# A change to a kernel

A Trainium2 kernel in raw Bass. Each change is traced through the code before it is run; then its result is given, and at the end why.

## The inputs

From the reference program:

~~~python
D_MODEL = 1024
BATCH = 1
SEQ = 512
DEPTH = 1
D_MIX = D_MODEL
D_ATT = D_MIX // 2
D_HYENA = D_MIX - D_ATT
DIFF_HEAD_DIM = 64
V_HEAD_DIM = 2 * DIFF_HEAD_DIM
N_DIFF_HEADS = D_ATT // V_HEAD_DIM
N_HYENA_GROUPS = 8
HYENA_GROUP_DIM = D_HYENA // N_HYENA_GROUPS
D_IN = 3 * D_ATT + 3 * D_HYENA
HYENA_SHORT_CONV = 3
HYENA_EMB_DIM = 33
HYENA_FILTER_ORDER = 64
HYENA_DECAY_TARGET = 1e-2
HYENA_FAST_DECAY = 0.3
HYENA_SLOW_DECAY = 1.5
D_FF = 2816
REL_BUCKETS = 32
REL_MAX_DIST = 128
Q_BLOCK = 128
RMS_EPS = 1e-6
kernel_name = "hymba_diffattn_hyena_macaron_encoder"
F32 = jnp.float32
_drawn_inputs = setup_inputs
def setup_inputs(seed: int = 0) -> dict:
    key = jax.random.key(seed)
    ks = iter(jax.random.split(key, 48))
    def nrm(shape, scale):
        return jax.random.normal(next(ks), shape, F32) * scale
    def gain(shape):
        return 1.0 + nrm(shape, 0.02)
    D, L, FO, E = D_MODEL, DEPTH, HYENA_FILTER_ORDER, HYENA_EMB_DIM
    return {
        "x": nrm((BATCH, SEQ, D), 1.0),
        "rel_bias": nrm((REL_BUCKETS, N_DIFF_HEADS), 0.2),
        "ffn1_norm": gain((L, D)),
        "ffn1_w_gate": nrm((L, D, D_FF), D ** -0.5),
        "ffn1_w_up": nrm((L, D, D_FF), D ** -0.5),
        "ffn1_w_down": nrm((L, D_FF, D), D_FF ** -0.5),
        "mix_norm": gain((L, D)),
        "w_in": nrm((L, D, D_IN), D ** -0.5),
        "lambda_q1": nrm((L, DIFF_HEAD_DIM), 0.1),
        "lambda_k1": nrm((L, DIFF_HEAD_DIM), 0.1),
        "lambda_q2": nrm((L, DIFF_HEAD_DIM), 0.1),
        "lambda_k2": nrm((L, DIFF_HEAD_DIM), 0.1),
        "diff_subln": gain((L, V_HEAD_DIM)),
        "hy_conv_w": nrm((L, HYENA_SHORT_CONV, 3 * D_HYENA), HYENA_SHORT_CONV ** -0.5),
        "hy_conv_b": nrm((L, 3 * D_HYENA), 0.02),
        "hy_f_w1": nrm((L, E, FO), E ** -0.5),
        "hy_f_b1": nrm((L, FO), 0.02),
        "hy_f_w2": nrm((L, FO, FO), FO ** -0.5),
        "hy_f_b2": nrm((L, FO), 0.02),
        "hy_f_w3": nrm((L, FO, FO), FO ** -0.5),
        "hy_f_b3": nrm((L, FO), 0.02),
        "hy_f_w4": nrm((L, FO, 2 * D_HYENA), FO ** -0.5),
        "hy_f_freq": gain((L, FO)),
        "hy_bias": nrm((L, D_HYENA), 1.0),
        "hy_out_norm": gain((L, D_HYENA)),
        "w_out": nrm((L, D_MIX, D), D_MIX ** -0.5),
        "ffn2_norm": gain((L, D)),
        "ffn2_w_gate": nrm((L, D, D_FF), D ** -0.5),
        "ffn2_w_up": nrm((L, D, D_FF), D ** -0.5),
        "ffn2_w_down": nrm((L, D_FF, D), D_FF ** -0.5),
        "final_norm": gain((D,)),
    }
def setup_inputs(seed=0):
    import zlib
    import numpy as np
    out = dict(_drawn_inputs(seed))
    spreads = {}
    factors = {'ffn1_norm': 4.617,
     'lambda_k1': 8.0,
     'lambda_q2': 8.0,
     'diff_subln': 7.276,
     'hy_conv_b': 2.856,
     'hy_f_b1': 3.487,
     'hy_f_b2': 3.319,
     'hy_f_b3': 2.706,
     'hy_f_freq': 5.004,
     'hy_out_norm': 5.692,
     'ffn2_norm': 8.0,
     'final_norm': 2.777}
    for name, (base, spread) in spreads.items():
        noise = np.random.default_rng([zlib.crc32(name.encode()), seed]).standard_normal(out[name].shape)
        drawn = base * np.exp(spread * noise) if base else spread * noise
        out[name] = __import__('jax').numpy.asarray(drawn.astype(out[name].dtype))
    for name, factor in factors.items():
        out[name] = (out[name] * factor).astype(out[name].dtype)
    return out
~~~

## The kernel

This version passes the check below. Parts that the changes do not touch are left out, as marked.

~~~python
from contextlib import ExitStack
import math
import numpy as np
import concourse.bass as bass
from concourse import mybir
F32 = mybir.dt.float32
F32R = mybir.dt.float32r
ALU = mybir.AluOpType
ACT = mybir.ActivationFunctionType
AX = mybir.AxisListType
P = 128
D = 1024
S = 512
FF = 2816
KD = D // P
NF = FF // P
NT = S // P
HEADS = 4
# ... lines 19 to 23 left out
FO = 64
# ... lines 25 to 30 left out
SPLIT = 2
N_FF1 = 0
N_DOWN1 = N_FF1 + 2 * NF
N_MIX = N_DOWN1 + 3 * KD
N_OUT = N_MIX + 6 * HEADS
N_FF2 = N_OUT + KD
N_DOWN2 = N_FF2 + 2 * NF
# ... lines 38 to 44 stand in the diff
FQ = S // 2
FORWARD_BANKS = [(0, 1, 4, 5), (6, 7, 3, 2)]
LONG_BANKS = (0, 1, 4, 5)
COLS = {}
_at = 0
for _name, _n in (("ffn1_norm", KD), ("mix_norm", KD), ("ffn2_norm", KD), ("final_norm", KD),
                  ("conv_w", 36), ("conv_b", 12), ("hy_bias", NG), ("hy_out_norm", NG),
                  ("subln", 1)):
    COLS[_name] = _at
    _at += _n
NCOLS = _at
# ... lines 56 to 58 left out
def build(nc, a, out):
    ctx = ExitStack()
    with ctx:
        def sem(name):
            return ctx.enter_context(nc.semaphore(name))
# ... lines 64 to 66 left out
        def place(name, shape, dt=F32, at=None):
            size = 4 * int(np.prod(shape[1:]))
            if at is None:
                at = top[0]
                top[0] += (size + 31) // 32 * 32
            t = nc.alloc_sbuf_tensor_at(name, shape, dt, offset=at)
            return t, at
        resid, _ = place("resid", [P, KD, S])
        x_hi, x_hi_at = place("x_hi", [P, KD, S], F32R)
        x_lo, x_lo_at = place("x_lo", [P, KD, S], F32R)
        raw, _ = place("raw", [P, RAW, 8, P])
        w_hi, _ = place("w_hi", [P, SPLIT, 8, P], F32R)
        w_lo, _ = place("w_lo", [P, SPLIT, 8, P], F32R)
        ident, _ = place("ident", [P, P])
        ones, _ = place("ones", [P, P])
        halves, _ = place("halves", [P, P])
        cols, _ = place("cols", [P, NCOLS])
        eps, _ = place("eps", [P, 1])
        rinv, _ = place("rinv", [P, S])
        ssq, _ = place("ssq", [P, S])
        lam_in, _ = place("lam_in", [P, 4, DK])
# ... lines 88 to 93 stand in the diff
        sin_t, _ = place("sin_t", [P, NT, FQ])
        cos_i, _ = place("cos_i", [P, 2, S])
        sin_i, _ = place("sin_i", [P, 2, S])
        act3, _ = place("act3", [FO, S])
        silu, silu_at = place("silu", [P, 2, S])
        mlp_u, tmp2_at = place("mlp_u", [FO, S])
        mlp_k, _ = place("mlp_k", [FO, S])
        _, vec_at = place("vec_room", [P, 2, S])
        hid_at = top[0]
        h_hi, _ = place("h_hi", [P, NF, S], F32R)
        h_lo, _ = place("h_lo", [P, NF, S], F32R)
# ... lines 105 to 108 left out
        hdiff, _ = place("hdiff", [P, NT, S])
        bias_w = S + 3 * P
        bias, bias_at = place("bias", [P, 2, bias_w])
        q_t, q_t_at = place("q_t", [P, S])
        k_t, k_t_at = place("k_t", [P, S])
        v_t, _ = place("v_t", [P, S])
        v_nat, _ = place("v_nat", [P, NT, P])
# ... lines 116 to 118 left out
        zpad, _ = place("zpad", [P, 3, 520])
        x0c, _ = place("x0c", [P, NG, S])
        vx, _ = place("vx", [P, NG, S])
        vx_nat, vx_nat_at = place("vx_nat", [P, NT, S])
        q_hi, _ = place("q_hi", [P, S], F32R)
        assert top[0] <= end
        q_lo, _ = place("q_lo", [P, S], F32R, at=q_t_at)
        k_lo, _ = place("k_lo", [P, S], F32R, at=k_t_at)
        sq, _ = place("sq", [P, 2, S], at=silu_at)
        logit, _ = place("logit", [P, 2, S], at=silu_at)
        prob, _ = place("prob", [P, 2, S], at=tmp2_at)
        conv, _ = place("conv", [P, 2, S], at=vec_at)
        vec, _ = place("vec", [HEADS, 2 * S], at=vec_at)
        decay, _ = place("decay", [P, NT, S], at=attn_at)
        decay_b, _ = place("decay_b", [P, S], at=attn_t_at)
        w4, _ = place("w4", [FO, 2 * D_HY], at=att_o_at)
        spec_p, _ = place("spec_p", [P, NT, S], at=attn_at)
        spec_q, _ = place("spec_q", [P, NT, S], at=attn_t_at)
        prod, _ = place("prod", [P, 8, S], at=hsum_at)
        sig, _ = place("sig", [P, 4, S], at=x_lo_at)
        even, _ = place("even", [P, 4, S], at=x_hi_at)
        row0, _ = place("row0", [1, 2, S], at=silu_at)
        hy_o, _ = place("hy_o", [P, NG, S], at=hsum_at + 4 * NT * S)
# ... lines 142 to 147 stand in the diff
        w2, _ = place("w2", [FO, FO], at=late_at + 4 * (S + FO))
        act_a, _ = place("act_a", [FO, 2, S], at=late_at + 4 * 2 * S)
        w3, _ = place("w3", [FO, FO], at=late_at + 4 * 4 * S)
        rel, _ = place("rel", [BUCKETS, HEADS], at=late_at + 4 * (4 * S + FO))
        onehot, _ = place("onehot", [BUCKETS, 2 * S], at=late_at + 4 * 5 * S)
        ma_hi, _ = place("ma_hi", [P, HEADS, S], F32R, at=q_t_at)
        ma_lo, _ = place("ma_lo", [P, HEADS, S], F32R, at=tmp2_at)
        mh_hi, _ = place("mh_hi", [P, NG, S], F32R, at=attn_at)
        mh_lo, _ = place("mh_lo", [P, NG, S], F32R, at=attn_t_at)
        squares, _ = place("squares", [P, HEADS, S], at=x_hi_at)
        squares_h, _ = place("squares_h", [P, NG, S], at=x_lo_at)
        x_fin, _ = place("x_fin", [P, KD, S], at=x_lo_at)
        o_nat, _ = place("o_nat", [P, NT, D], at=x_hi_at)
        rcol, _ = place("rcol", [P, 8], at=silu_at)
        bank = [ctx.enter_context(nc.psum_tensor(f"bank{i}", [P, S], F32)) for i in range(8)]
        vec_dram = nc.dram_tensor("vec_dram", [HEADS, 2 * S], F32, kind="Internal").ap()
        raw_landed = [sem(f"raw_landed{i}") for i in range(RAW)]
        w_hi_made, w_split, w_used = sem("w_hi_made"), sem("w_split"), sem("w_used")
        x_landed = [sem(f"x_landed{k}") for k in range(4)]
        gain_landed = sem("gain_landed")
        ident_landed, cols_landed, mlp_landed, lam_landed, dft_landed, late_landed, filt_landed = (
            sem(n) for n in ("ident_landed", "cols_landed", "mlp_landed", "lam_landed",
                             "dft_landed", "late_landed", "filt_landed"))
# ... lines 171 to 176 stand in the diff
        gate_scaled, gate_act, up_scaled, h_made, h_hi_made, h_split = (
            sem(n) for n in ("gate_scaled", "gate_act", "up_scaled", "h_made", "h_hi_made", "h_split"))
        mlp_sum, mlp_arg, mlp_act, vec_sum, vec_set = (
            sem(n) for n in ("mlp_sum", "mlp_arg", "mlp_act", "vec_sum", "vec_set"))
        lam_dot, lam_exp = sem("lam_dot"), sem("lam_exp")
        filt_sum, filt_read, filt_set = sem("filt_sum"), sem("filt_read"), sem("filt_set")
        qk_hi_made, qk_split = sem("qk_hi_made"), sem("qk_split")
        proj_read, score_sum, logit_set, max_set, prob_set, attn_set = (
            sem(n) for n in ("proj_read", "score_sum", "logit_set", "max_set", "prob_set", "attn_set"))
        v_turned, v_set, attn_turned, attn_t_set, pv_sum, att_o_set = (
            sem(n) for n in ("v_turned", "v_set", "attn_turned", "attn_t_set", "pv_sum", "att_o_set"))
        tap_set, conv_set, vx_set, vx_turned, vx_nat_set = (
            sem(n) for n in ("tap_set", "conv_set", "vx_set", "vx_turned", "vx_nat_set"))
        prod_set, prod_read, spec_q_set, pool_chain = (
            sem(n) for n in ("prod_set", "prod_read", "spec_q_set", "pool_chain"))
        kern_even, spec_even = sem("kern_even"), sem("spec_even")
        kern_sum, kern_set, dft_sum, spec_read, spec_set, long_sum, hy_o_set = (
            sem(n) for n in ("kern_sum", "kern_set", "dft_sum", "spec_read", "spec_set", "long_sum", "hy_o_set"))
        mix_wide = sem("mix_wide")
        mix_sq, mix_col_sum, mix_root, mix_inv, mix_spread, mix_scaled, mix_hi_made, mix_split = (
            sem(n) for n in ("mix_sq", "mix_col_sum", "mix_root", "mix_inv", "mix_spread", "mix_scaled",
                             "mix_hi_made", "mix_split"))
        fin_set, fin_turned, col_sum, col_root, rcol_set, out_even, out_odd = (
            sem(n) for n in ("fin_set", "fin_turned", "col_sum", "col_root", "rcol_set", "out_even", "out_odd"))
        dve_chain = sem("dve_chain")
        def wait(eng, s, count):
            if not (isinstance(count, int) and count <= 0):
                eng.wait_ge(s, count)
        def number(n0, stride=0, i=0):
            return n0 + i * stride if stride else n0
        def col(name, k=0):
            return cols[:, COLS[name] + k:COLS[name] + k + 1]
# ... lines 209 to 215 left out
        def _(sp):
            def load(src, kb, n0, stride=0, i=0):
                slot = n0 % RAW
                wait(sp, w_split, number(n0 - RAW + 1, stride, i))
                dst = raw[:, slot, 0:kb, :]
                if src.shape[1] != kb:
                    dst = dst.rearrange("p (k j) c -> p k (j c)", j=2)
                sp.dma_start(dst, src).then_inc(raw_landed[slot], 16)
            def others():
                sp.dma_start(z_t[:], a["c_z"]).then_inc(mlp_landed, 16)
                sp.dma_start(w1[:], a["hy_f_w1"][0]).then_inc(mlp_landed, 16)
                with nc.allow_non_contiguous_dma(reason="columns of constants"):
# ... lines 228 to 231 left out
                    for name, key in (("mix_norm", "mix_norm"), ("ffn2_norm", "ffn2_norm"),
# ... lines 233 to 235 left out
                        sp.dma_start(cols[:, COLS[name]:COLS[name] + src.shape[1]], src).then_inc(cols_landed, 16)
# ... lines 237 to 241 left out
                for k, name in enumerate(("lambda_q1", "lambda_k1", "lambda_q2", "lambda_k2")):
                    sp.dma_start(lam_in[:, k, :], a[name].to_broadcast([P, DK])).then_inc(lam_landed, 16)
# ... lines 244 to 249 left out
            def gate_up(wg, wu, n_first):
                g = wg.rearrange("(k p) f -> p k f", p=P)
                u = wu.rearrange("(k p) f -> p k f", p=P)
                def body(i):
# ... lines 254 to 262 stand in the diff
                w = wd.rearrange("(k p) d -> p k d", p=P)
                with sp.Fori(0, 2) as i:
                    for j in range(4):
# ... lines 266 to 272 stand in the diff
            w = a["w_in"][0].rearrange("(k p) f -> p k f", p=P)
            for h in range(HEADS):
                for m in range(6):
                    load(w[:, :, m * D_ATT + h * P:m * D_ATT + (h + 1) * P], KD, N_MIX + 6 * h + m)
            w = a["w_out"][0].rearrange("(k p) f -> p k f", p=P)
            for n, (part, pair) in enumerate(OUT_TILES):
                load(w[:, 4 * part:4 * part + 4, 2 * pair * P:2 * (pair + 1) * P], KD, N_OUT + n)
            gate_up(a["ffn2_w_gate"][0], a["ffn2_w_up"][0], N_FF2)
# ... lines 281 to 289 left out
        def _(pool):
            nc.gpsimd.memset(ones[:], 1.0).then_inc(consts_set, 1)
            nc.gpsimd.memset(eps[:], EPS).then_inc(consts_set, 1)
            nc.gpsimd.memset(halves[:], 0.0).then_inc(halves_zero, 1)
            pool.wait_ge(halves_zero, 1)
            nc.gpsimd.memset(halves[0:64, 0:64], 1.0).then_inc(consts_set, 1)
# ... lines 296 to 309 stand in the diff
            pool.wait_ge(vec_stored, 16)
            pool.wait_ge(w_used, N_MIX)
            nc.gpsimd.memset(zpad[:], 0.0).then_inc(pads_set, 1)
            for h in range(HEADS):
                wait(pool, logit_set, 2 * NT * (h - 1))
                toeplitz = bass.AP(vec_dram.tensor, vec_dram.offset + h * 2 * S, [[1, P], [1, bias_w]])
                pool.dma_start(bias[:, h % 2, :], toeplitz).then_inc(bias_landed[h % 2], 16)
# ... lines 317 to 322 left out
            for f in range(2):
# ... lines 324 to 333 left out
                if f == 0:
                    pool.wait_ge(prod_set, 2)
                    combine(row0[:, 1, :], prod[0:1, 1, :], prod[0:1, 3, :], ALU.subtract).then_inc(prod_read, 1)
                combine(spec_q[:, 2 * f, :], near, far, ALU.subtract)
# ... lines 338 to 344 left out
            squares(2)
            squares(3)
# ... lines 347 to 355 stand in the diff
                wait(act, w_used, number(n0 - SPLIT + 1, stride, i))
# ... lines 357 to 370 stand in the diff
                nc.scalar.activation(act3[:] if k == 2 else act_a[:, k, :], mlp_u[:], ACT.Sin).then_inc(mlp_act, 1)
            def gate_up(ffn, n_first, i, first=False, other=None):
                for b in range(2):
# ... lines 374 to 390 stand in the diff
                for j in range(4):
                    for c in range(3):
# ... lines 393 to 407 stand in the diff
                down(1, i)
            act.wait_ge(w_used, N_MIX)
# ... lines 410 to 412 left out
            def exps(h, qb):
                for c in range(2):
                    n = 2 * (NT * h + qb) + c
                    act.wait_ge(max_set, n + 1)
                    wait(act, attn_set, NT * h + qb)
                    nc.scalar.activation(prob[:, c, :], logit[:, c, :], ACT.Exp, bias=soft[:, c:c + 1],
                                         scale=-1.0, accum_out=soft[:, 2 + c:3 + c]).then_inc(prob_set, 1)
            def tap(h, m):
                act.wait_ge(proj_read, 6 * h + 3 + m + 1)
                if m:
                    wait(act, vx_set, h)
                dst = x0c[:, h, :] if m == 0 else conv[:, m - 1, :]
                nc.scalar.activation(dst, zpad[:, m, 1:S + 1], ACT.Identity, bias=col("conv_b", 4 * m + h),
                                     scale=col("conv_w", 12 + 4 * m + h)).then_inc(tap_set, 1)
# ... lines 427 to 430 left out
            def attended(h):
                for kt in range(NT):
                    act.wait_ge(attn_turned, NT * h + kt + 1)
                    nc.scalar.copy(attn_t[:, kt, :], bank[4 + kt % 2][:]).then_inc(attn_t_set, 1)
                act.wait_ge(pv_sum, h + 1)
                nc.scalar.copy(att_o[:, h, :].rearrange("p (t q) -> p t q", t=NT), back_to_front(bank[6][:])).then_inc(att_o_set, 1)
# ... lines 437 to 464 left out
            def mix_square(k):
                act.wait_ge(att_o_set if k < 4 else hy_o_set, k % 4 + 1)
                src, dst = (att_o, squares) if k < 4 else (hy_o, squares_h)
                nc.scalar.activation(dst[:, k % 4, :], src[:, k % 4, :], ACT.Square).then_inc(mix_sq, 1)
            def mix_rms(part):
# ... lines 470 to 472 left out
                nc.scalar.activation(mix_r[:, at:at + n], src, ACT.Sqrt, bias=eps[:],
                                     scale=1.0 / (64 if part == 2 else P)).then_inc(mix_root, 1)
# ... lines 475 to 479 left out
            def mix_hi(k):
                act.wait_ge(mix_scaled, k + 1)
                dst, gain = (ma_hi[:, k, :], col("subln")) if k < 4 else (mh_hi[:, k - 4, :], col("hy_out_norm", k - 4))
# ... lines 483 to 533 left out
            nc.scalar.activation(rcol[:, 0:NT], bank[7][:, 0:NT], ACT.Sqrt, bias=eps[:], scale=1.0 / D).then_inc(col_root, 1)
            act.wait_ge(rcol_set, 1)
            for t in range(NT):
                act.wait_ge(fin_turned, 2 * t + 1)
                nc.scalar.activation(o_nat[:, t, 0:4 * P], bank[2 * t][:], ACT.Copy, scale=rcol[:, 4 + t:5 + t]).then_inc(out_even, 1)
        @block.vector
        def _(dve):
# ... lines 541 to 545 left out
            def split(kb, n0, stride=0, i=0):
                slot, half = n0 % RAW, n0 % SPLIT
                dve.wait_ge(w_hi_made, number(n0 + 1, stride, i))
                nc.vector.tensor_tensor(w_lo[:, half, 0:kb, :], raw[:, slot, 0:kb, :],
                                        w_hi[:, half, 0:kb, :].bitcast(F32), ALU.subtract).then_inc(w_split, 1)
            def resid_add(s, j, stride=0, i=0):
                at = number(j, stride, i)
                per = PER_BLOCK[s]
                if s == 2:
                    dve.wait_ge(w_used, N_OUT + OUT_DONE[j // 2] + 1)
                    acc = bank[OUT_BANKS[j // 2][j % 2]][:]
                else:
                    dve.wait_ge(w_used, number(N_STAGE[s] + per * (j + 1), per * stride, i))
                    acc = bank[4 + j % 2][:]
                if s == 2:
                    ins = nc.vector.tensor_tensor(resid[:, at, :], resid[:, at, :], acc, ALU.add)
# ... lines 562 to 574 stand in the diff
                def turn(part):
                    link(nc.vector.scalar_tensor_tensor(mlp_u[:], mlp_k[:], -part, mlp_u[:], ALU.mult, ALU.add))
                def argument():
                    if k == 0:
                        dve.wait_ge(mlp_landed, 16 * 8)
                    dve.wait_ge(mlp_sum, k + 1)
                    link(nc.vector.tensor_scalar(mlp_u[:], bank[6][0:FO, :], mlp_c[:, k:k + 1], mlp_c[:, 3:4], ALU.add, ALU.mult))
                    link(nc.vector.tensor_scalar(mlp_k[:], mlp_u[:], 0.5 / math.pi, ROUND, ALU.mult, ALU.add))
                def turns():
                    link(nc.vector.tensor_scalar(mlp_k[:], mlp_k[:], ROUND, None, ALU.subtract))
                    turn(TWO_PI_PARTS[0])
                def rest():
                    turn(TWO_PI_PARTS[1])
                    turn(TWO_PI_PARTS[2])
                def clamp():
                    nc.vector.tensor_scalar(mlp_u[:], mlp_u[:], 3.1415925, -3.1415925, ALU.min, ALU.max).then_inc(mlp_arg, 1)
                return argument, turns, rest, clamp
            def gate_up(ffn, n_first, i, first=False, other=()):
                other = list(other) + [lambda: None] * 4
                for b in range(2):
# ... lines 595 to 603 stand in the diff
                    nc.vector.tensor_tensor(bank[b][:], bank[b][:], rinv[:], ALU.mult).then_inc(gate_scaled, 1)
                    if not early:
                        split(8, n + 2, 4, i)
# ... lines 607 to 613 stand in the diff
                    nc.vector.tensor_tensor(bank[2 + b][:], bank[2 + b][:], silu[:, b, :], ALU.mult).then_inc(h_made, 1)
                    dve.wait_ge(h_hi_made, number(f0 + 1, 2, i))
                    at = number(b, 2, i)
                    nc.vector.tensor_tensor(h_lo[:, at, :], bank[2 + b][:], h_hi[:, at, :].bitcast(F32),
                                            ALU.subtract).then_inc(h_split, 1)
                    other[2 * b + 1]()
            def down(s, i, last=False):
                for j in range(4):
                    for c in range(3):
                        if not (last and j == 3 and c == 2):
                            split(CHUNKS[(c + 1) % 3][1], N_STAGE[s] + 3 * j + c + 1, 12, i)
                    resid_add(s, j, 4, i)
                    if s < 3:
# ... lines 627 to 647 stand in the diff
            dve.wait_ge(lam_landed, 16 * 4)
# ... lines 649 to 655 stand in the diff
                down(1, i)
            def minus_lambda():
                dve.wait_ge(lam_exp, 1)
                link(nc.vector.tensor_tensor(lam[:, 4:5], lam[:, 3:4], lam[:, 2:3], ALU.subtract))
                link(nc.vector.tensor_scalar(lam[:, 5:6], lam[:, 4:5], LAMBDA_INIT, None, ALU.subtract))
            def project(h, m, dst):
                n = 6 * h + m
                dve.wait_ge(w_used, N_MIX + n + 1)
                src, r = bank[n % 2][:], rinv[:]
                if m == 0:
                    src, r = (x.rearrange("p (t q) -> p t q", t=NT) for x in (src, r))
                    dst = back_to_front(dst)
                nc.vector.tensor_tensor(dst, src, r, ALU.mult).then_inc(proj_read, 1)
            def split_qk(h, m):
                dve.wait_ge(qk_hi_made, 2 * h + m + 1)
                lo, src, hi = ((q_lo, q_t, q_hi), (k_lo, k_t, k_hi))[m]
                nc.vector.tensor_tensor(lo[:], src[:], hi[:].bitcast(F32), ALU.subtract).then_inc(qk_split, 1)
            def filters(t):
# ... lines 674 to 676 left out
                wait(dve, filt_set, 2 * t)
                nc.vector.tensor_tensor(hdiff[:, t, :], f, decay[:, t, :], ALU.mult).then_inc(filt_read, 1)
                nc.vector.tensor_tensor(back, b, decay_b[:] if t == 0 else decay[:, t, :], ALU.mult).then_inc(filt_read, 1)
                dve.wait_ge(filt_read, 2 * t + 2)
                nc.vector.tensor_tensor(hsum[:, t, :], hdiff[:, t, :], back, ALU.add).then_inc(filt_set, 1)
                nc.vector.tensor_tensor(hdiff[:, t, :], hdiff[:, t, :], back, ALU.subtract).then_inc(filt_set, 1)
# ... lines 683 to 705 left out
            def taps(h, m):
                dst = x0c[:, h, :] if m == 0 else conv[:, m - 1, :]
# ... lines 708 to 758 left out
            def mix_scale(k):
                dve.wait_ge(mix_spread, k + 1)
                dst = att_o[:, k, :] if k < 4 else hy_o[:, k - 4, :]
                nc.vector.scalar_tensor_tensor(dst, dst, (1.0 - LAMBDA_INIT) if k < 4 else 1.0, bank[MIX_BANK[k]][:],
                                               ALU.mult, ALU.mult).then_inc(mix_scaled, 1)
            def mix_lo(k):
                dve.wait_ge(mix_hi_made, k + 1)
                src, hi, lo, gain = ((att_o[:, k, :], ma_hi[:, k, :], ma_lo[:, k, :], col("subln")) if k < 4 else
# ... lines 767 to 778 left out
            def kernel_spectrum(k):
# ... lines 780 to 782 left out
                dst = kern_p if k < 2 else kern_q
# ... lines 784 to 808 left out
            def mult(dst, x, y):
                return nc.vector.tensor_tensor(dst, x, y, ALU.mult)
            for f in range(2):
# ... lines 812 to 850 left out
                nc.vector.tensor_tensor(spec_p[:, 2 * f + 1, :], near_a, far_a, ALU.subtract).then_inc(spec_set, 1)
# ... lines 852 to 873 left out
            gate_up(1, N_FF2, 0, first=True)
            with dve.Fori(1, NF // 2) as i:
                gate_up(1, N_FF2, i)
            down(3, 0)
            down(3, 1, last=True)
            dve.wait_ge(col_root, 1)
            nc.vector.reciprocal(rcol[:, 4:8], rcol[:, 0:4]).then_inc(rcol_set, 1)
            dve.wait_ge(rcol_set, 1)
            for t in range(NT):
                dve.wait_ge(fin_turned, 2 * t + 2)
# ... lines 884 to 890 stand in the diff
                for k, (hi, lo) in enumerate(operand):
                    if ready:
                        pe.wait_ge(ready[0], ready[1] + k + 1)
# ... lines 894 to 909 stand in the diff
                        sum_squares(2 * ffn)
                    tile(bank[2 + b][:], x_ops, n + 1, 4, i)
                    if other and b == 0:
# ... lines 913 to 919 stand in the diff
                             ready=(h_split, NF * (s // 2) + k0) if first and j == 0 else None)
            def mlp(k):
                src = (z_t[:], act_a[:, 0, :], act_a[:, 1, :])[k]
                if k == 0:
# ... lines 924 to 945 stand in the diff
            down(1, 1)
            def project(h, m):
                n = 6 * h + m
                wait(pe, proj_read, n - 1)
                tile(bank[n % 2][:], x_ops, N_MIX + n, ready=(x_split, KD) if n == 0 else None)
            def scores(h, qb):
                for c in range(2):
                    wait(pe, logit_set, 2 * (NT * h + qb) + c - 1)
# ... lines 954 to 967 left out
            def attend(h):
                pe.wait_ge(attn_set, NT * (h + 1))
                def turn(kt):
                    wait(pe, attn_t_set, NT * h + kt - 1)
# ... lines 972 to 977 left out
                wait(pe, att_o_set, h)
# ... lines 979 to 984 left out
            for h in range(HEADS):
                project(h, 0)
                if h == 0:
                    sum_squares(1)
# ... lines 989 to 995 stand in the diff
                            nc.tensor.matmul(bank[4 + 2 * (t % 2) + k][:], act3[:, of_parity(t)],
                                             w4[:, k * D_HY:(k + 1) * D_HY], start=True, stop=True).then_inc(filt_sum, 1)
# ... lines 998 to 1004 left out
                wait(pe, vx_nat_set, h)
                wait(pe, filt_read, 2 * NT)
# ... lines 1007 to 1026 left out
            def spread(k):
# ... lines 1028 to 1039 left out
                dst = bank[MIX_BANK[k]]
# ... lines 1041 to 1109 left out
            def out_half(n, jj):
                part, pair = OUT_TILES[n]
                hi, lo = ((ma_hi, ma_lo), (mh_hi, mh_lo))[part]
                half = n % SPLIT
                dst = bank[OUT_BANKS[pair][jj]][:]
# ... lines 1115 to 1121 left out
                if jj:
                    ins.then_inc(w_used, 1)
            pe.wait_ge(w_split, N_OUT + 1)
# ... lines 1125 to 1127 left out
            def out_1():
                pe.wait_ge(w_split, N_OUT + 2)
# ... lines 1130 to 1134 left out
            pe.wait_ge(w_split, N_OUT + 3)
# ... lines 1136 to 1144 left out
            for n in range(3, KD):
                pe.wait_ge(w_split, N_OUT + n + 1)
                if n == 6:
# ... lines 1148 to 1164 stand in the diff
                        pe.wait_ge(col_root, 1)
                    for j in range(4):
                        pe.wait_ge(fin_set, 4 * half + j + 1)
                        ins = nc.tensor.transpose(bank[2 * t + half][:, j * P:(j + 1) * P],
                                                  x_fin[:, 4 * half + j, t * P:(t + 1) * P], ident[:])
                    ins.then_inc(fin_turned, 1)
def constants():
# ... lines 1172 to 1185 left out
    hi, lo = math.log(1e-2) / 0.3, math.log(1e-2) / 1.5
# ... lines 1187 to 1221 left out
~~~

## The check

Each version is built for the chip and then run in the instruction-level simulator with its race detector on. The run must end, and the outputs must be finite and agree with the reference within bounds. A version can fail by a data race, a semaphore race, a deadlock, NaN or inf, wrong values, a read of memory that it has not written, or a refusal by the build. The simulator fills memory that was never written with NaN and refuses most reads of bytes that still belong to an earlier tile. The race detector takes semaphore waits and drains, with what follows from them, as order. Queue order serves between TensorE's matmuls and transposes, except in the row-tile case below; on another engine it does not order a compute instruction's write after an earlier compute instruction's read, whatever the distance. It also counts as data races, when nothing orders them, two engines on one PSUM bank and 32-partition quadrant, reads included; two matmuls from different row tiles of one tiling mode into one bank and quadrant; and two Pool instructions in which different Q7 cores both read or both write the same 16 partitions, the cores being counted from each operand's start partition. A wait on an engine's compute instruction covers its earlier compute instructions. Most reads of SBUF or PSUM bytes last written under another tensor's name are refused, padding included.

## Change 1, to the kernel above

~~~diff
--- before.py
+++ after.py
@@ -38,7 +38,9 @@
 N_END = N_DOWN2 + 3 * KD
 assert all(n % RAW == 0 for n in (N_DOWN1, N_MIX, N_OUT, N_FF2, N_DOWN2, N_END))
 MIX_BANK = (4, 5, 4, 3, 5, 4, 5, 4)
-X_BANKS = (3, 4, 5, 6)
+X_BANKS = (4, 5, 6, 1, 3, 7, 4, 5)
+KEPT_BY_ACT = 2
+WARM = 10
 OUT_TILES = [(0, 0), (0, 1), (0, 2), (1, 0), (1, 1), (1, 2), (0, 3), (1, 3)]
 OUT_DONE = [OUT_TILES.index((1, pair)) for pair in range(4)]
 OUT_BANKS = [(3, 6), (2, 7), (0, 1), (4, 5)]
@@ -88,6 +90,7 @@
         lam, _ = place("lam", [P, 8])
         mix_r, _ = place("mix_r", [P, 48])
         soft, _ = place("soft", [P, 8])
+        x_r, _ = place("x_r", [P, 16])
         mlp_c, _ = place("mlp_c", [FO, 4])
         k_hi, _ = place("k_hi", [P, S], F32R)
         cos_t, _ = place("cos_t", [P, NT, FQ])
@@ -142,6 +145,7 @@
         kern_p, _ = place("kern_p", [P, NT, S], at=x_hi_at + 4 * 4 * S)
         kern_q, _ = place("kern_q", [P, NT, S], at=x_lo_at + 4 * 4 * S)
         x_nat, _ = place("x_nat", [P, NT, D], at=hid_at)
+        gain_rows, _ = place("gain_rows", [KD, P], at=tmp2_at)
         late_at = hid_at + 4 * (2 * NF - 7) * S
         z_t, _ = place("z_t", [EMB, S], at=late_at)
         w1, _ = place("w1", [EMB, FO], at=late_at + 4 * S)
@@ -171,6 +175,9 @@
         vec_stored, stored = sem("vec_stored"), sem("stored")
         bias_landed = [sem(f"bias_landed{i}") for i in range(2)]
         consts_set, halves_zero, pads_set = sem("consts_set"), sem("halves_zero"), sem("pads_set")
+        gain_turned, gain_set, x_kept_act, x_kept = (
+            sem(n) for n in ("gain_turned", "gain_set", "x_kept_act", "x_kept"))
+        x_sq, x_root, x_inv, x_spread = (sem(n) for n in ("x_sq", "x_root", "x_inv", "x_spread"))
         x_turned, resid_set, resid_sq, ssq_added, x_hi_made, x_split = (
             sem(n) for n in ("x_turned", "resid_set", "resid_sq", "ssq_added", "x_hi_made", "x_split"))
         ssq_summed, root_made, rinv_made = sem("ssq_summed"), sem("root_made"), sem("rinv_made")
@@ -254,9 +261,18 @@
                     for b in range(2):
                         load(g[:, :, bass.ds((i * 2 + b) * P, P)], KD, n_first + 2 * b, 4, i)
                         load(u[:, :, bass.ds((i * 2 + b) * P, P)], KD, n_first + 2 * b + 1, 4, i)
-                body(0)
                 if n_first == N_FF1:
+                    load(g[:, :, 0:P], KD, 0)
+                    x_chunk(0)
+                    x_chunk(1)
+                    load(u[:, :, 0:P], KD, 1)
+                    x_chunk(2)
+                    x_chunk(3)
+                    load(g[:, :, P:2 * P], KD, 2)
+                    load(u[:, :, P:2 * P], KD, 3)
                     others()
+                else:
+                    body(0)
                 with sp.Fori(1, NF // 2) as i:
                     body(i)
             def down(wd, n_first):
@@ -266,7 +282,7 @@
                         for c, (k0, kb) in enumerate(CHUNKS):
                             load(w[:, k0:k0 + kb, bass.ds((i * 4 + j) * P, P)], kb, n_first + 3 * j + c, 12, i)
             x = a["x"][0].rearrange("(t p) d -> p t d", p=P)
-            for k in range(4):
+            def x_chunk(k):
                 sp.dma_start(x_nat[:, :, 2 * k * P:2 * (k + 1) * P], x[:, :, 2 * k * P:2 * (k + 1) * P]).then_inc(x_landed[k], 16)
             gate_up(a["ffn1_w_gate"][0], a["ffn1_w_up"][0], N_FF1)
             down(a["ffn1_w_down"][0], N_DOWN1)
@@ -296,14 +312,13 @@
             nc.gpsimd.memset(halves[64:128, 64:128], 1.0).then_inc(consts_set, 1)
             pool.wait_ge(consts_set, 4)
             def squares(s):
-                wait(pool, ssq_summed, s)
+                wait(pool, ssq_summed, s - 1)
                 nc.gpsimd.memset(ssq[:], 0.0).then_inc(ssq_added, 1)
                 with pool.Fori(0, KD // 2) as i:
                     for b in range(2):
-                        pool.wait_ge(resid_sq, number(KD * s + b + 1, 2, i))
-                        pool.wait_ge(ssq_added, number((KD + 1) * s + b + 1, 2, i))
+                        pool.wait_ge(resid_sq, number(KD * (s - 1) + b + 1, 2, i))
+                        pool.wait_ge(ssq_added, number((KD + 1) * (s - 1) + b + 1, 2, i))
                         nc.gpsimd.tensor_tensor(ssq[:], ssq[:], sq[:, b, :], ALU.add).then_inc(ssq_added, 1)
-            squares(0)
             pool.wait_ge(vec_set, 2)
             pool.dma_start(vec_dram, vec[:]).then_inc(vec_stored, 16)
             squares(1)
@@ -347,9 +362,7 @@
         @block.scalar
         def _(act):
             act.dma_start(ident[:], a["c_ident"]).then_inc(ident_landed, 16)
-            with nc.allow_non_contiguous_dma(reason="columns of constants"):
-                act.dma_start(cols[:, COLS["ffn1_norm"]:COLS["ffn1_norm"] + KD],
-                              a["ffn1_norm"].rearrange("o (k p) -> p (o k)", p=P)).then_inc(gain_landed, 16)
+            act.dma_start(gain_rows[:], a["ffn1_norm"].rearrange("o (k p) -> (o k) p", p=P)).then_inc(gain_landed, 16)
             def split(kb, n0, stride=0, i=0):
                 slot, half = n0 % RAW, n0 % SPLIT
                 act.wait_ge(raw_landed[slot], number(16 * (n0 // RAW + 1), 16 * stride // RAW, i))
@@ -357,14 +370,14 @@
                 nc.scalar.copy(w_hi[:, half, 0:kb, :], raw[:, slot, 0:kb, :]).then_inc(w_hi_made, 1)
             def resid_block(s, j, stride=0, i=0):
                 at = number(j, stride, i)
-                act.wait_ge(resid_set, number(KD * s + j + 1, stride, i))
-                wait(act, ssq_added, number((KD + 1) * s + j, stride, i))
+                act.wait_ge(resid_set, number(KD * (s - 1) + j + 1, stride, i))
+                wait(act, ssq_added, number((KD + 1) * (s - 1) + j, stride, i))
                 nc.scalar.activation(sq[:, j % 2, :], resid[:, at, :], ACT.Square).then_inc(resid_sq, 1)
                 if s < 3:
                     nc.scalar.activation(x_hi[:, at, :], resid[:, at, :], ACT.Copy,
                                          scale=cols[:, bass.ds(at + COLS[GAIN[s]], 1)]).then_inc(x_hi_made, 1)
             def root(s):
-                act.wait_ge(ssq_summed, s + 1)
+                act.wait_ge(ssq_summed, s)
                 nc.scalar.activation(rinv[:], bank[7][:], ACT.Sqrt, bias=eps[:], scale=1.0 / D).then_inc(root_made, 1)
             def mlp_sin(k):
                 act.wait_ge(mlp_arg, k + 1)
@@ -374,17 +387,25 @@
                     f0 = NF * ffn + b
                     n = n_first + 2 * b
                     early = first and b == 0
-                    if not (first and b == 1):
+                    head = early and ffn == 0
+                    if not (first and b == 1) and not head:
                         split(8, n + 1, 4, i)
                     if other and b == 0:
                         other()
-                    if early:
+                    if head:
+                        x_squares(0, 2)
+                        split(8, 2)
+                        x_squares(2, 4)
+                        x_roots()
+                        split(8, 3)
+                    elif early:
                         root(2 * ffn)
                         split(8, n + 2, 4, i)
                     act.wait_ge(gate_scaled, number(f0 + 1, 2, i))
                     wait(act, h_made, number(f0 - 1, 2, i))
                     nc.scalar.activation(silu[:, b, :], bank[b][:], ACT.Silu).then_inc(gate_act, 1)
-                    split(8, n + (3 if early else 2), 4, i)
+                    if not head:
+                        split(8, n + (3 if early else 2), 4, i)
                     act.wait_ge(h_made, number(f0 + 1, 2, i))
                     nc.scalar.copy(h_hi[:, number(b, 2, i), :], bank[2 + b][:]).then_inc(h_hi_made, 1)
             def down(s, i, last=False):
@@ -393,15 +414,35 @@
                         if not (last and j == 3 and c == 2):
                             split(CHUNKS[(c + 1) % 3][1], N_STAGE[s] + 3 * j + c + 1, 12, i)
                     resid_block(s, j, 4, i)
+            def x_high(j):
+                act.wait_ge(x_turned, j + 1)
+                nc.scalar.activation(x_hi[:, j, :], bank[X_BANKS[j]][:], ACT.Copy,
+                                     scale=col("ffn1_norm", j)).then_inc(x_hi_made, 1)
+            def x_keep(j):
+                nc.scalar.copy(resid[:, j, :], bank[X_BANKS[j]][:]).then_inc(x_kept_act, 1)
+            def x_squares(t0, t1):
+                for t in range(t0, t1):
+                    nc.scalar.activation(sq[:].rearrange("p b s -> p (b s)"), x_nat[:, t, :], ACT.Square,
+                                         accum_out=x_r[:, t:t + 1]).then_inc(x_sq, 1)
+            def x_roots():
+                act.wait_ge(x_sq, NT)
+                nc.scalar.activation(x_r[:, 4:8], x_r[:, 0:4], ACT.Sqrt, bias=eps[:], scale=1.0 / D).then_inc(x_root, 1)
             act.wait_ge(consts_set, 4)
-            act.wait_ge(gain_landed, 16)
-            for j in range(KD):
-                if j == 2:
-                    split(8, 0)
-                resid_block(0, j)
-            for i in range(4):
-                gate_up(0, N_FF1, i, first=i == 0, other=(lambda: mlp_sin(i - 1)) if i else None)
-            with act.Fori(4, NF // 2) as i:
+            nc.scalar.activation(x_r[:, 12:13], eps[:], ACT.Sqrt)
+            split(8, 0)
+            act.wait_ge(gain_set, 1)
+            x_high(0)
+            x_high(1)
+            x_keep(0)
+            split(8, 1)
+            x_keep(1)
+            for j in range(2, KD):
+                x_high(j)
+            for k in range(4):
+                act.wait_ge(x_landed[k], 16)
+            for i in range(5):
+                gate_up(0, N_FF1, i, first=i == 0, other=(lambda: mlp_sin(i - 2)) if i > 1 else None)
+            with act.Fori(5, NF // 2) as i:
                 gate_up(0, N_FF1, i)
             act.wait_ge(cols_landed, 16 * 10)
             with act.Fori(0, 2) as i:
@@ -562,13 +603,24 @@
                 else:
                     ins = nc.vector.scalar_tensor_tensor(resid[:, at, :], acc, 0.5, resid[:, at, :], ALU.mult, ALU.add)
                 ins.then_inc(resid_set, 1)
+            def x_low(j):
+                dve.wait_ge(x_hi_made, j + 1)
+                nc.vector.scalar_tensor_tensor(x_lo[:, j, :], bank[X_BANKS[j]][:], col("ffn1_norm", j),
+                                               x_hi[:, j, :].bitcast(F32), ALU.mult, ALU.subtract).then_inc(x_split, 1)
+            def x_inverse():
+                dve.wait_ge(x_root, 1)
+                nc.vector.reciprocal(x_r[:, 8:12], x_r[:, 4:8]).then_inc(x_inv, 1)
+            def x_rinv():
+                dve.wait_ge(x_spread, 1)
+                nc.vector.tensor_copy(rinv[:], bank[7][:]).then_inc(rinv_made, 1)
+                dve.wait_ge(rinv_made, 1)
             def resid_split(s, j, stride=0, i=0):
                 at = number(j, stride, i)
                 dve.wait_ge(x_hi_made, number(KD * s + j + 1, stride, i))
                 nc.vector.scalar_tensor_tensor(x_lo[:, at, :], resid[:, at, :], cols[:, bass.ds(at + COLS[GAIN[s]], 1)],
                                                x_hi[:, at, :].bitcast(F32), ALU.mult, ALU.subtract).then_inc(x_split, 1)
             def invert(s):
-                dve.wait_ge(root_made, s + 1)
+                dve.wait_ge(root_made, s)
                 nc.vector.reciprocal(rinv[:], rinv[:]).then_inc(rinv_made, 1)
                 dve.wait_ge(rinv_made, s + 1)
             def mlp_argument(k):
@@ -595,9 +647,15 @@
                     f0 = NF * ffn + b
                     n = n_first + 2 * b
                     early = first and b == 0
-                    if not (first and b == 1):
+                    head = early and ffn == 0
+                    if not (first and b == 1) and not head:
                         split(8, n + 1, 4, i)
-                    if early:
+                    if head:
+                        split(8, 2)
+                        x_inverse()
+                        split(8, 3)
+                        x_rinv()
+                    elif early:
                         split(8, n + 2, 4, i)
                         invert(2 * ffn)
                     dve.wait_ge(w_used, number(n + 1, 4, i))
@@ -607,7 +665,7 @@
                     other[2 * b]()
                     dve.wait_ge(w_used, number(n + 2, 4, i))
                     nc.vector.tensor_tensor(bank[2 + b][:], bank[2 + b][:], rinv[:], ALU.mult).then_inc(up_scaled, 1)
-                    if early:
+                    if early and not head:
                         split(8, n + 3, 4, i)
                     dve.wait_ge(gate_act, number(f0 + 1, 2, i))
                     dve.wait_ge(up_scaled, number(f0 + 1, 2, i))
@@ -627,21 +685,22 @@
                         resid_split(s, j, 4, i)
                     else:
                         at = number(j, 4, i)
-                        dve.wait_ge(resid_set, number(KD * s + j + 1, 4, i))
+                        dve.wait_ge(resid_set, number(KD * (s - 1) + j + 1, 4, i))
                         nc.vector.tensor_scalar(x_fin[:, at, :], resid[:, at, :],
                                                 cols[:, bass.ds(at + COLS["final_norm"], 1)], None, ALU.mult).then_inc(fin_set, 1)
-            dve.wait_ge(gain_landed, 16)
-            for j in range(KD + 1):
-                if j == 3:
-                    split(8, 0)
-                if j < KD:
-                    dve.wait_ge(x_turned, j + 1)
-                    nc.vector.tensor_copy(resid[:, j, :], bank[X_BANKS[j % 4]][:]).then_inc(resid_set, 1)
-                if j:
-                    dve.wait_ge(resid_set, j)
-                    resid_split(0, j - 1)
-            for i in range(3):
-                gate_up(0, N_FF1, i, first=i == 0, other=mlp_argument(i))
+            dve.wait_ge(gain_turned, 1)
+            nc.vector.tensor_copy(cols[:, COLS["ffn1_norm"]:COLS["ffn1_norm"] + KD], bank[2][:, 0:KD]).then_inc(gain_set, 1)
+            dve.wait_ge(gain_set, 1)
+            split(8, 0)
+            x_low(0)
+            x_low(1)
+            split(8, 1)
+            for j in range(2, KD):
+                x_low(j)
+            for j in range(KEPT_BY_ACT, KD):
+                nc.vector.tensor_copy(resid[:, j, :], bank[X_BANKS[j]][:]).then_inc(x_kept, 1)
+            for i in range(4):
+                gate_up(0, N_FF1, i, first=i == 0, other=mlp_argument(i - 1) if i else ())
             for k in range(2):
                 dve.wait_ge(vec_sum, k + 1)
                 nc.vector.tensor_copy(vec[:, k * S:(k + 1) * S], bank[4 + k][0:HEADS, :]).then_inc(vec_set, 1)
@@ -649,7 +708,7 @@
             for k in range(2):
                 nc.vector.tensor_tensor_reduce(lam_in[:, 2 * k, :], lam_in[:, 2 * k, :], lam_in[:, 2 * k + 1, :], 1.0, 0.0,
                                                ALU.mult, ALU.add, lam[:, k:k + 1]).then_inc(lam_dot, 1)
-            with dve.Fori(3, NF // 2) as i:
+            with dve.Fori(4, NF // 2) as i:
                 gate_up(0, N_FF1, i)
             dve.wait_ge(cols_landed, 16 * 10)
             with dve.Fori(0, 2) as i:
@@ -884,7 +943,7 @@
                 nc.vector.tensor_scalar(o_nat[:, t, 4 * P:], bank[2 * t + 1][:], rcol[:, 4 + t:5 + t], None, ALU.mult).then_inc(out_odd, 1)
         @block.tensor
         def _(pe):
-            def tile(dst, operand, n0, stride=0, i=0, first=True, last=True, ready=None):
+            def tile(dst, operand, n0, stride=0, i=0, first=True, last=True, ready=None, between=None):
                 half = n0 % SPLIT
                 pe.wait_ge(w_split, number(n0 + 1, stride, i))
                 kb = len(operand)
@@ -894,16 +953,26 @@
                     nc.tensor.matmul(dst, w_hi[:, half, k, :], hi, start=first and k == 0, stop=False)
                     nc.tensor.matmul(dst, w_hi[:, half, k, :], lo, start=False, stop=False)
                     ins = nc.tensor.matmul(dst, w_lo[:, half, k, :], hi, start=False, stop=last and k == kb - 1)
+                    if between and k == kb // 2:
+                        between()
                 ins.then_inc(w_used, 1)
             x_ops = [(x_hi[:, k, :], x_lo[:, k, :]) for k in range(KD)]
             h_ops = [(h_hi[:, k, :], h_lo[:, k, :]) for k in range(NF)]
             def sum_squares(s):
-                pe.wait_ge(ssq_added, (KD + 1) * (s + 1))
+                pe.wait_ge(ssq_added, (KD + 1) * s)
                 nc.tensor.matmul(bank[7][:], ones[:], ssq[:], start=True, stop=True).then_inc(ssq_summed, 1)
             def gate_up(ffn, n_first, i, first=False, other=None):
                 for b in range(2):
                     f0 = NF * ffn + b
                     n = n_first + 2 * b
+                    if first and ffn == 0:
+                        if b == 0:
+                            continue
+                        pe.wait_ge(x_kept, 2)
+                        tile(bank[1][:], x_ops, 2, between=x_spreads)
+                        pe.wait_ge(x_kept, 3)
+                        tile(bank[3][:], x_ops, 3)
+                        continue
                     wait(pe, h_split, number(f0 - 1, 2, i))
                     tile(bank[b][:], x_ops, n, 4, i, ready=(x_split, 16 * ffn) if first and b == 0 else None)
                     if first and b == 0:
@@ -913,7 +982,7 @@
                         other()
             def down(s, i, first=False):
                 for j in range(4):
-                    pe.wait_ge(resid_set, number(KD * s + j - 1, 4, i))
+                    wait(pe, resid_set, number(KD * (s - 1) + j - 1, 4, i))
                     for c, (k0, kb) in enumerate(CHUNKS):
                         tile(bank[4 + j % 2][:], h_ops[k0:k0 + kb], N_STAGE[s] + 3 * j + c, 12, i,
                              first=c == 0, last=c == 2,
@@ -924,22 +993,55 @@
                     pe.wait_ge(mlp_landed, 16 * 8)
                 wait(pe, mlp_act, k)
                 nc.tensor.matmul(bank[6][0:FO, :], (w1, w2, w3)[k][:], src, start=True, stop=True).then_inc(mlp_sum, 1)
+            def x_turn(k):
+                pe.wait_ge(x_landed[k], 16)
+                for j in (2 * k, 2 * k + 1):
+                    if j >= 6:
+                        pe.wait_ge(x_kept_act, j - 5)
+                        pe.wait_ge(x_split, j - 5)
+                    for t in range(NT):
+                        ins = nc.tensor.transpose(bank[X_BANKS[j]][:, t * P:(t + 1) * P], x_nat[:, t, j * P:(j + 1) * P], ident[:])
+                    ins.then_inc(x_turned, 1)
+            def x_part(n, ks):
+                for k in ks:
+                    pe.wait_ge(x_split, k + 1)
+                    hi, lo = x_ops[k]
+                    nc.tensor.matmul(bank[2 * n][:], w_hi[:, n, k, :], hi, start=k == 0, stop=False)
+                    nc.tensor.matmul(bank[2 * n][:], w_hi[:, n, k, :], lo, start=False, stop=False)
+                    ins = nc.tensor.matmul(bank[2 * n][:], w_lo[:, n, k, :], hi, start=False, stop=k == KD - 1)
+                if ks[-1] == KD - 1:
+                    ins.then_inc(w_used, 1)
+            def x_spreads():
+                pe.wait_ge(x_inv, 1)
+                pe.wait_ge(x_kept, 4)
+                for t in range(NT):
+                    ins = nc.tensor.matmul(bank[7][:, t * P:(t + 1) * P], x_r[:, 8 + t:9 + t].to_broadcast([P, P]), ident[:],
+                                           start=True, stop=True)
+                ins.then_inc(x_spread, 1)
+            pe.wait_ge(consts_set, 1)
+            for _ in range(WARM):
+                nc.tensor.matmul(bank[0][:, 0:P], ones[:], ones[:], start=True, stop=True)
             pe.wait_ge(ident_landed, 16)
-            for j in range(KD):
-                if j % 2 == 0:
-                    pe.wait_ge(x_landed[j // 2], 16)
-                wait(pe, resid_set, j - 3)
-                for t in range(NT):
-                    ins = nc.tensor.transpose(bank[X_BANKS[j % 4]][:, t * P:(t + 1) * P], x_nat[:, t, j * P:(j + 1) * P], ident[:])
-                ins.then_inc(x_turned, 1)
-            pe.wait_ge(consts_set, 4)
-            for i in range(3):
-                gate_up(0, N_FF1, i, first=i == 0, other=lambda: mlp(i))
+            pe.wait_ge(gain_landed, 16)
+            nc.tensor.transpose(bank[2][:, 0:KD], gain_rows[:], ident[0:KD, 0:KD]).then_inc(gain_turned, 1)
+            x_turn(0)
+            x_turn(1)
+            pe.wait_ge(w_split, 1)
+            x_part(0, (0, 1))
+            x_turn(2)
+            pe.wait_ge(w_split, 2)
+            x_part(1, (0, 1))
+            x_part(0, (2, 3))
+            x_turn(3)
+            x_part(0, (4, 5, 6, 7))
+            x_part(1, (2, 3, 4, 5, 6, 7))
+            for i in range(4):
+                gate_up(0, N_FF1, i, first=i == 0, other=(lambda: mlp(i - 1)) if i else None)
             pe.wait_ge(late_landed, 32)
             for k in range(2):
                 nc.tensor.matmul(bank[4 + k][0:HEADS, :], rel[:], onehot[:, k * S:(k + 1) * S],
                                  start=True, stop=True).then_inc(vec_sum, 1)
-            with pe.Fori(3, NF // 2) as i:
+            with pe.Fori(4, NF // 2) as i:
                 gate_up(0, N_FF1, i)
             pe.wait_ge(vec_set, 2)
             down(1, 0, first=True)
@@ -989,7 +1091,7 @@
                 project(h, 1)
                 if h == 0:
                     pe.wait_ge(filt_landed, 16 * 3)
-                    pe.wait_ge(root_made, 2)
+                    pe.wait_ge(root_made, 1)
                     for t in range(NT):
                         wait(pe, filt_read, 2 * (t - 1))
                         for k in range(2):
@@ -1148,17 +1250,17 @@
                     pe.wait_ge(mix_scaled, 8)
                 out_half(n, 0)
                 out_half(n, 1)
-            pe.wait_ge(resid_set, 2 * KD + 6)
+            pe.wait_ge(resid_set, KD + 6)
             gate_up(1, N_FF2, 0, first=True)
             with pe.Fori(1, NF // 2) as i:
                 gate_up(1, N_FF2, i)
             down(3, 0, first=True)
             down(3, 1)
-            pe.wait_ge(resid_set, 4 * KD)
+            pe.wait_ge(resid_set, 3 * KD)
             for t in range(NT):
                 for half in range(2):
                     if t == NT - 1 and half == 1:
-                        pe.wait_ge(ssq_added, 4 * (KD + 1))
+                        pe.wait_ge(ssq_added, 3 * (KD + 1))
                         for c in range(NT):
                             nc.tensor.matmul(bank[7][:, c:c + 1], ssq[:, c * P:(c + 1) * P], ones[:, 0:1],
                                              start=True, stop=True).then_inc(col_sum, 1)
~~~

### Trace

1. Hunks in order.
- Constants: `X_BANKS = (4, 5, 6, 1, 3, 7, 4, 5)`, `KEPT_BY_ACT = 2`, `WARM = 10`.
- New `x_r` [P,16]; `gain_rows` [8,128] at `tmp2_at`, over `mlp_u`.
- New semaphores `gain_turned`, `gain_set`, `x_kept_act`, `x_kept`, `x_sq`, `x_root`, `x_inv`, `x_spread`.
- SP: `x_chunk(k)` interleaved with weight loads 0 to 3.
- Pool: `squares(0)` removed, counts use `s - 1`.
- ACT: `gain_rows` DMA; shifted counts; `x_high`, `x_keep`, `x_squares`, `x_roots`; warm Sqrt; `mlp_sin(i - 2)`; loop from 5.
- DVE: `x_low`, `x_inverse`, `x_rinv`; gain copy from bank 2; `resid` copies j = 2..7; `mlp_argument(i - 1)`; loop from 4.
- PE: `between`, `x_turn`, `x_part`, `x_spreads`, warm matmuls into bank 0, gain transpose into bank 2, `mlp(i - 1)`; tail counts lowered.

2. Shifted counts. `resid_set` now starts in `down(1)`: `resid_block(1, 0)` waits 1; PE's `KD * (s - 1) + j - 1` is -1 and 0 for j = 0, 1 of the first call, skipped by `wait`. Tail waits 2·KD+6 → KD+6, 4·KD → 3·KD each drop by 8; `ssq_added` drops by 9. `root(1)` waits `ssq_summed` 1; `invert(1)` waits `root_made` 1 and `rinv_made` 2, `x_rinv` having given the first. `x_hi_made` and `x_split` still get 8 at s = 0, so `KD * s + j + 1` holds. Consistent.

3. `consts_set` on PE. `pe.wait_ge(consts_set, 4)` became `pe.wait_ge(consts_set, 1)`. All four increments come from Pool memsets in queue order, the first on `ones`. One producer, so 1 names the `ones` memset. `halves` is read by PE later, after waits on ACT results that follow `act.wait_ge(consts_set, 4)`.

4. Gain path. DMA writes `gain_rows`; PE waits `gain_landed` 16 and transposes [8,128] with `ident[0:8, 0:8]` into `bank[2][:, 0:8]`, fp32. DVE waits `gain_turned`, copies to `cols`, increments `gain_set`; ACT and DVE both wait on it. Can `x_part(1, (0, 1))` overwrite bank 2 early? It waits `w_split` 2, a later DVE instruction than the copy. `mlp_u` is first written in `argument`, after `mlp_sum`, a later PE instruction than the transpose.

5. Weight halves, SPLIT = 2. ACT splits: 0, 1, then 2, 3 in `head`; b = 1 skips `n + 1` and does `split(8, 4)`. DVE: 0, 1, 2, 3, then `if not early: split(8, n + 2)` gives 4. Split 2 waits `w_used` 1, raised by `x_part(0, (4..7))`; split 3 waits 2, raised by `x_part(1, (2..7))`. `w_used` 1 to 4 map to banks 0, 2, 1, 3, as `gate_up` expects.

6. Two engines on one X bank? `x_low(j)` waits `x_hi_made` j+1, so DVE reads after `x_high(j)`. But `x_keep(0)` reads bank 4 on ACT with no wait. ACT order: `x_high(0)`, `x_high(1)`, `x_keep(0)`, `split(8, 1)`, `x_keep(1)`. DVE order: `split(8, 0)`, `x_low(0)`, `x_low(1)`, `split(8, 1)`.
- `x_low(0)` reads `bank[X_BANKS[0]]` = bank 4 after `x_hi_made` 1, which covers ACT only up to `x_high(0)`.
- `x_keep(0)` reads bank 4 too. ACT's waits before it: `consts_set` 4, `raw_landed[0]`, `gain_set` 1, `x_turned` 1 and 2. `gain_set` covers DVE only up to the gain copy. `x_turned` 2 comes from `x_turn(0)`, which waits only on `x_landed[0]` (j < 6).
- Nothing orders `x_keep(0)` against `x_low(0)` in either direction: DVE's first wait covering `x_keep(0)` is `w_hi_made` 2 in `split(8, 1)`, after `x_low(0)`.
The Trainium skill, "PSUM — Partial Sum Buffer", states that a ScalarE read and a VectorE read of one bank and quadrant collide, and the check counts such a pair as a data race. Both read all 128 partitions of bank 4.

7. The same test for j = 1, bank 5. `x_keep(1)` follows ACT's `split(8, 1)`, whose waits are `raw_landed[1]` and `w_used` 0 (skipped). SP's load 1 waits `w_split` `1 - RAW + 1`; RAW is left out, but for RAW ≥ 2 this is skipped. `x_low(1)` waits `x_hi_made` 2 only. A second unordered ACT/DVE pair, on bank 5. The printed `x_keep` has no `x_split` wait, and `x_turn` waiting on both `x_kept_act` and `x_split` orders each against PE, not against each other.

8. Remaining X banks. j = 6, 7 reuse banks 4, 5 after `x_kept_act` and `x_split` j−5: closed. DVE copies j = 2..7 follow `x_low(7)`, which covers all `x_high`. `x_kept` 1..6 map to banks 6, 1, 3, 7, 4, 5. `tile(bank[1])` waits 2, `tile(bank[3])` waits 3, `x_spreads` waits 4 for bank 7. Bank 6 is rewritten by `mlp(0)` after those waits. Banks 4, 5 are rewritten after `h_split` waits.

9. Deadlock? `x_turn(3)` needs `x_kept_act` 2, which needs `consts_set` 4, `raw_landed[0]`, `gain_set` 1, `x_turned` 2 and `raw_landed[1]`. `x_part(0, (2, 3))` needs `x_split` 4, from `x_turn(1)`. In `head`, DVE's `split(8, 2)` precedes `x_inverse`; PE's tile 2 needs `w_split` 3, then `x_inv` midway, from `x_roots` ← `x_sq` 4, with ACT blocked only on `w_used` 1. DVE's split 3 needs ACT's split 3 ← `w_used` 2, already raised. `x_rinv` needs `x_spread`, from tile 2. No cycle.

10. `x_squares`. Each writes the 1024 columns of `sq` and one column of `x_r`; `x_nat` is covered by ACT's four `x_landed` waits. Four writes to `sq` follow each other on ACT without a wait; whether the detector orders same-engine write after write, the Trainium skill does not say, so this is a possible further race. `silu` shares those bytes and is written after `x_sq` 4. `x_nat` lies under `h_hi`, first written after `h_made`, later than all its reads.

11. `x_spreads`. Stationary `x_r[:, 8+t]` broadcast to [P,P], moving `ident`: out[m, n] = rinv of token t·128+n, the needed layout. Four `start=True` matmuls write disjoint columns of bank 7, with no accumulation there; bank 1's open group is in another bank. Whether the build accepts a step-0 stationary operand, the Trainium skill does not say.

12. MLP shift. PE `mlp(k)` at i = k+1, DVE `mlp_argument(k)` at i = k+1, ACT `mlp_sin(k)` at i = k+2 up to i = 4. `mlp(1)` at i = 2 waits `mlp_act` 1, which ACT raises at i = 2 after one split needing only an earlier `w_used`. `vec_sum` follows i = 3 on both PE and DVE.

13. Weighing. A build refusal of the broadcast operand is possible but unsupported. The unordered reads of bank 4 by `x_keep(0)` and `x_low(0)` exist on every schedule and come in the first microseconds, before steps 10 and 11 run; bank 5 repeats it. The version is expected to fail with a PSUM bank race.

Verdict before the run: it fails with a data race (chance of passing: 6 in 100).

### Result

The version failed with a data race.

~~~text
PsumBankConflict: PSUM bank conflict (core 0): DVE READ(bank4) and the earlier Activation READ(bank4) both use PSUM bank 4, partitions 0-31, and nothing orders them: the earlier instruction is Activation instruction #7 and engine DVE is only synchronized with Activation instructions through #5.
Prior Instruction I-682 : ACT TensorCopy out=[dt.float32@resid_49_set:[[4096, 128], [1, 512]]] in=[dt.float32@bank4_set:[[512, 128], [1, 512]]]  update:S[x_kept_act]++1
Current Instruction I-1643 : DVE TensorScalarPtr wait:S[x_hi_made]>=1 out=[dt.float32r@x_lo_51_set:[[4096, 128], [1, 512]]] in=[dt.float32@bank4_set:[[512, 128], [1, 512]], dt.float32@cols_58_set:[[89, 128], [1, 1]], dt.float32@x_hi_50_set:[[4096, 128], [1, 512]]] op0=AluOpType.mult reverse0=False op1=AluOpType.subtract reverse1=False apply_transpose=False is_tensor_scalar_addr=False is_scalar_tensor_tensor=True is_tensor_tensor_scan=False negate_second_output=False  update:S[x_split]++1
~~~

## Trying a fix

Steps 6 and 7 found it: I-682 is `x_keep(0)`, Activation #7; I-1643 is `x_low(0)`, whose `x_hi_made` wait covers Activation only through #5. Both read bank 4; `x_keep(1)` repeats it on bank 5. `x_keep(j)` must wait for `x_split` j + 1.

~~~diff
--- before.py
+++ after.py
@@ -420,4 +420,5 @@
                                      scale=col("ffn1_norm", j)).then_inc(x_hi_made, 1)
             def x_keep(j):
+                act.wait_ge(x_split, j + 1)
                 nc.scalar.copy(resid[:, j, :], bank[X_BANKS[j]][:]).then_inc(x_kept_act, 1)
             def x_squares(t0, t1):
~~~

`x_low(j)` is the instruction that raises `x_split` to j + 1, so each copy on ACT now follows the DVE read of its bank. No cycle arises: `x_low(0)` and `x_low(1)` need only `gain_set`, the first split and `x_hi_made` 1 and 2, all earlier on ACT. The remaining risks are the four unwaited writes of `sq` in `x_squares` and the broadcast operand in `x_spreads`, which the early fault may have hidden. Chance of passing: 80 in 100.

The patched version failed with a data race.

~~~text
RaceCondition: Single-core race (core 0)
WRITE(sq_97) without proper synchronization with prior op WRITE(sq_97) which is Activation instruction #16, but this WRITE is only synchronized with Activation instructions through #11.
Prior Instruction I-704 : ACT Activation wait:S[x_landed3]>=16 out=[dt.float32@sq_97_set:[[1024, 128], [1, 1024]], dt.float32@x_r_66_set:[[16, 128], [1, 1]]] in=[dt.float32@x_nat_114_set:[[4096, 128], [1, 1024]], 0, 1, 0] func=ActivationFunctionType.Square  update:S[x_sq]++1
Current Instruction I-705 : ACT Activation out=[dt.float32@sq_97_set:[[1024, 128], [1, 1024]], dt.float32@x_r_66_set+1:[[16, 128], [1, 1]]] in=[dt.float32@x_nat_114_set+1024:[[4096, 128], [1, 1024]], 0, 1, 0] func=ActivationFunctionType.Square  update:S[x_sq]++1
~~~

### A second try, on top of the first

The first fault is gone: the run got past the bank 4 and 5 reads, and a fault they hid now shows, the one step 10 left open. I-704 and I-705 are the first two `Square` activations of `x_squares`: both write all 1024 columns of `sq`, the first is Activation #16, and the second is ordered only after #11. Their `x_r` columns differ, so `sq` alone conflicts. The loop has no wait, so queue order stands alone on ACT, and that does not serve here. The pairs t = 1, 2 and t = 2, 3 have the same slip, the latter with only `split(8, 2)` between. Each activation raises `x_sq` once, so activation t needs `x_sq` at t first. A wait inside the loop covers every pair; separate scratch for each t would need more space.

~~~diff
--- before.py
+++ after.py
@@ -424,4 +424,5 @@
             def x_squares(t0, t1):
                 for t in range(t0, t1):
+                    wait(act, x_sq, t)
                     nc.scalar.activation(sq[:].rearrange("p b s -> p (b s)"), x_nat[:, t, :], ACT.Square,
                                          accum_out=x_r[:, t:t + 1]).then_inc(x_sq, 1)
~~~

`wait` skips t = 0, and the counts 1, 2 and 3 come from ACT instructions already issued, so no cycle can form. The first `silu` write over these bytes follows `gate_scaled`, which DVE raises after `x_root`, itself after `x_sq` 4. What remains is a fault later in the run, such as a shifted count in a part left out; the bank, weight-half and `x_r` orders recounted from the printed code all close. Chance of passing: 85 in 100.

The patched version passed the check.

The pass confirms that the two waits together end both faults. The first wait was run alone in the first try and got past the bank fault; the second was never run without the first, and nothing was run on a chip. They order the reads and writes themselves, so this cures. ACT now waits for `x_low(0)` before `split(8, 1)`; the `x_keep` calls could stand later, but `x_keep(0)` before `x_high(6)` and `x_keep(1)` before `x_high(7)`, whose transposes wait for them. Two slips: `split(8, 2)` stands between t = 1 and t = 2, not 2 and 3, and "all earlier on ACT" is wrong for `gain_set`, raised by DVE.

## Why change 1 failed

The rule for the first fault: two engines on one PSUM bank and 32-partition quadrant need an order, reads included. The check says so, and the Trainium skill, "PSUM — Partial Sum Buffer", agrees. Before the change VectorE alone read the X banks, and ScalarE squared and scaled from `resid` in SBUF.

The rule for the second: the run shows that the race detector does not take queue order on ScalarE as order between two writes of the same bytes; a semaphore wait or a drain has to give it. Before the change `resid_block` alternated the halves of `sq` and waited on `ssq_added` before it reused one. `x_squares` writes both halves each time.

A chip could be harmed by the first: that page reports a collision error and mostly wrong read data when ScalarE and VectorE reads of one bank and quadrant overlap, and both reads here become ready just after `x_high(0)` and `x_high(1)` (not run on a chip). The squares in `sq` are read by nothing before `silu` overwrites them; only the sums in `x_r` are used.

The trace in hindsight. Step 6 decided the first failure and named the reported pair. Step 7's second pair, on bank 5, was never reported: the first run stopped before it, and the patch closed both; that step's argument rested in part on the left-out RAW. Step 10's doubt is settled: the second run refused the unordered `sq` writes, and the patched version passes with `wait(act, x_sq, t)`. Step 11's doubt is settled for the build and the simulator, which accepted the broadcast stationary operand; this settles nothing about the chip.

To carry over. When a change gives one PSUM bank and quadrant a second reader on another engine, check that a semaphore wait or a drain, with what follows from it, orders the two readers against each other; each waiting on the producer, or the next writer waiting on both, does not order them. Check scratch outputs too: for this check, a loop that rewrites the same bytes on one engine other than TensorE needs a wait or a drain that orders its writes, even where nothing reads them.
